# A change to a kernel

A Trainium2 kernel in Tile. Each change is traced through the code before it is run; then its result is given, and at the end why.

## The inputs

From the reference program:

~~~python
D_MODEL = 2048
BATCH = 1
SEQ = 256
DEPTH = 1
D_MIX = D_MODEL
ATTN_WIDTH = D_MIX // 2
SSM_WIDTH = D_MIX - ATTN_WIDTH
DIFF_HEAD_DIM = 64
N_DIFF_HEADS = ATTN_WIDTH // (2 * DIFF_HEAD_DIM)
SSM_GROUP = 16
N_SSM_GROUPS = SSM_WIDTH // SSM_GROUP
SSM_STATE = 64
D_FF = ((8 * D_MODEL) // 3 + 255) // 256 * 256
Q_BLOCK = 128
DT_MIN = 1e-3
DT_MAX = 1e-1
LN_EPS = 1e-5
RMS_EPS = 1e-5
DEEPNORM_ALPHA = (2 * DEPTH) ** 0.25
DEEPNORM_BETA = (8 * DEPTH) ** -0.25
FFN_RES_WEIGHT = 0.5
N_SUBLAYERS = 3
IN_COLS = 3 * ATTN_WIDTH + SSM_WIDTH
kernel_name = 'hymba_style_diffattn_s5_macaron_deepnorm_adaln'
~~~

The reference program's inputs, by name, type and shape:

~~~text
x: float32 [1, 256, 2048]
c: float32 [1, 2048]
w_cond: float32 [1, 2048, 18432]
b_cond: float32 [1, 18432]
ffn1_w1: float32 [1, 2048, 5632]
ffn1_w3: float32 [1, 2048, 5632]
ffn1_w2: float32 [1, 5632, 2048]
w_in: float32 [1, 2048, 4096]
lambda_q1: float32 [1, 64]
lambda_k1: float32 [1, 64]
lambda_q2: float32 [1, 64]
lambda_k2: float32 [1, 64]
subln_g: float32 [1, 128]
ssm_a_re: float32 [1, 64, 64]
ssm_a_im: float32 [1, 64, 64]
ssm_log_dt: float32 [1, 64]
ssm_b_re: float32 [1, 64, 64, 16]
ssm_b_im: float32 [1, 64, 64, 16]
ssm_c_re: float32 [1, 64, 16, 64]
ssm_c_im: float32 [1, 64, 16, 64]
ssm_d: float32 [1, 1024]
glu_w: float32 [1, 1024, 1024]
glu_b: float32 [1, 1024]
w_out: float32 [1, 2048, 2048]
ffn2_w1: float32 [1, 2048, 5632]
ffn2_w3: float32 [1, 2048, 5632]
ffn2_w2: float32 [1, 5632, 2048]
ln_g: float32 [1, 3, 2048]
ln_b: float32 [1, 3, 2048]
~~~

## The kernel

This version passes the check below. Parts that the changes do not touch are left out, as marked.

~~~python
import math
from contextlib import ExitStack
import numpy as np
import concourse.bass as bass
import concourse.tile as tile
from concourse import mybir
from concourse.masks import make_identity
F32 = mybir.dt.float32
F32R = mybir.dt.float32r
I32 = mybir.dt.int32
AF = mybir.ActivationFunctionType
ALU = mybir.AluOpType
AX = mybir.AxisListType
D = 2048
T = 256
F = 5632
NK = D // 128
NF = F // 128
ALPHA = 2.0 ** 0.25
EPS = 1e-5
LAMBDA_INIT = 0.8 - 0.6 * math.exp(0.0)
PIECES = ((0, 16), (16, 16), (32, 12))
NH = 8
NG = 32
NSLAB = 12
GVB = 4
CH = 1024
# ... lines 28 to 34 stand in the diff
R_MX = (0.6, 1.0)
R_F2 = (1.0, 0.4)
R_SW = 72
AFF = (1, 66)
O_AT = (61, 69)
H_AT = 21
AV_AT = (57, 65)
S5_AT = 17
S5_STEP = 4
LOAD_X = 222
Z_AT = (230, 234)
MAGIC = 12582912.0
NEG = -1.0e30
class Later:
    def __init__(self, engine):
        self.engine, self.ops = engine, []
    def __getattr__(self, name):
        def call(out, *a, **k):
# ... lines 53 to 55 left out
            self.ops.append((0.07 + n / 960.0, lambda: getattr(self.engine, name)(out, *a, **k)))
# ... lines 57 to 60 left out
class Job:
    def __init__(self, mm, src, post=None, hold=False):
        self.mm, self.src, self.hold = mm, src, hold
        self.pre, self.post = [], [post] if post else []
def tile_layer(tc, A, out):
    nc = tc.nc
    V, S, PE, SP, GP = nc.vector, nc.scalar, nc.tensor, nc.sync, nc.gpsimd
    with ExitStack() as ctx:
        sb = ctx.enter_context(tc.tile_pool(name="sb", bufs=1))
        ring = ctx.enter_context(tc.tile_pool(name="ring", bufs=2))
        gvp = ctx.enter_context(tc.tile_pool(name="gvp", bufs=2))
        tmp = ctx.enter_context(tc.tile_pool(name="tmp", bufs=2))
# ... lines 73 to 75 left out
        def psum():
            return psp.tile([128, 512], F32, tag="ps", name="ps")
        def slab(name, dt=F32):
            return sb.tile([128, D], dt, tag="slab", name=name, bufs=NSLAB)
        def small(shape, name, bufs=2, dt=F32, tag=None):
            return tmp.tile(shape, dt, tag=tag or name, name=name, bufs=bufs)
        def w1(shape, name):
            return small(shape, name, 5, tag="w1")
        def w2(shape, name):
            return small(shape, name, 3, tag="w2")
# ... lines 86 to 94 left out
        ones = sb.tile([128, 1], F32, tag="ones", name="ones")
        V.memset(ones, 1.0)
# ... lines 97 to 101 left out
        shapes = dict(cT=(NK,), bcT=(9, NK), lngT=(3, NK), lnbT=(3, NK), s5a=(3, NG), s5d=(8,), glub=(8,), sublng=(1,))
        sizes = {k: int(np.prod(v)) for k, v in shapes.items()}
        cst = sb.tile([128, sum(sizes.values())], F32, tag="cst", name="cst")
        SP.dma_start(cst, A["cst"])
        view, o = {}, 0
        for k, v in shapes.items():
            x = cst[:, o:o + sizes[k]]
            view[k] = x.rearrange("p (a b) -> p a b", a=v[0]) if len(v) == 2 else x
            o += sizes[k]
        cT, bcT, lngT, lnbT, s5a, s5d, glub, sublng = (view[k] for k in shapes)
        lamv = w1([128, 4, 64], "lamv")
        SP.dma_start(lamv, A["lamv"].rearrange("(o a) b -> o a b", o=1).to_broadcast([128, 4, 64]))
        sc = sb.tile([128, NK], F32, tag="sc", name="sc")
        S.activation(sc, cT, AF.Silu)
        lam = sb.tile([128, 1], F32, tag="lam", name="lam")
        growD = dram.tile([3, D], F32, tag="growD", name="growD")
        scrA = dram.tile([8, 128, 1024], F32, tag="scrA", name="scrA")
        scrB = dram.tile([8, 128, D], F32, tag="scrB", name="scrB")
        KD = dram.tile([8, 128, 128], F32, tag="KD", name="KD")
        sD = dram.tile([1024, 4, 64], F32, tag="sD", name="sD")
# ... lines 122 to 133 stand in the diff
                rows = A["w_cond"][kt * 128:(kt + 1) * 128]
                if kind == "p":
                    SP.dma_start(t.rearrange("p (b x) -> p b x", b=2), rows[:, blk * D:(blk + 2) * D]
                                 .rearrange("p (b q x) -> p b q x", b=2, q=4)[:, :, i, :])
                else:
                    SP.dma_start(t, rows[:, blk * D + i * 1024:blk * D + (i + 1) * 1024])
                gv_tiles[n] = t
                gv_n["load"] += 1
        def gv_step():
            n = gv_n["done"]
            gv_load(n + GVB)
# ... lines 145 to 164 stand in the diff
                def finish():
                    p, gs, bt = P.pop("p"), GS[blk][:, ks], BT[blk][:, ks]
                    V.scalar_tensor_tensor(out=gs, in0=p[:, 4:8], scalar=1.0, in1=bcT[:, blk + 1, ks],
                                           op0=ALU.add, op1=ALU.add)
                    if blk == 0:
                        V.tensor_tensor(bt, p[:, 0:4], bcT[:, blk, ks], op=ALU.add)
                    else:
                        sub = blk // 3 - 1
                        V.tensor_tensor(bt, lnbT[:, sub, ks], gs, op=ALU.mult)
                        V.tensor_tensor(bt, bt, bcT[:, blk, ks], op=ALU.add)
                        V.tensor_tensor(bt, bt, p[:, 0:4], op=ALU.add)
                        V.tensor_tensor(gs, gs, lngT[:, sub, ks], op=ALU.mult)
                    st["ready", blk, i] = True
                    if ("xT", blk, i) in st:
                        modulate(blk, i)
# ... lines 180 to 182 left out
            sub = blk // 3
            def gate(q):
                def go():
                    p = psum()[0:1, :]
                    PE.matmul(p, ones, a[:, (q % 2) * 512:(q % 2 + 1) * 512], start=True, stop=False,
                              skip_group_check=True)
                    for j in range(4):
                        PE.matmul(p[:, j * 128:(j + 1) * 128], bcT[:, blk, 4 * q + j:4 * q + j + 1], ident,
                                  start=False, stop=j == 3, skip_group_check=True)
                    g = w2([1, 512], "grow")
                    V.tensor_scalar(g, p, 1.0, 1.0 if sub == 1 else 0.5, op0=ALU.add, op1=ALU.mult)
                    GP.dma_start(growD[sub:sub + 1, q * 512:(q + 1) * 512], g)
                    if q == 3:
                        st["ready", blk] = True
# ... lines 197 to 199 left out
        def modulate(blk, q):
            x = st.pop(("xT", blk, q))
            for k in range(4 * q, 4 * q + 4):
                put(kx(st["U"][0], k), kx(st["U"][1], k), x[:, (k % 4) * T:(k % 4 + 1) * T],
                    GS[blk][:, k:k + 1], BT[blk][:, k:k + 1], k % 2)
        pending = []
        def gv_later(n, f):
            pending.append(f)
# ... lines 208 to 211 left out
            stream.later(n, go)
        def gv_until(*key):
            while key not in st:
                if pending:
                    pending.pop(0)()
                else:
                    gv_step()
        def drain():
            st["gv_credit"] += st["gv_rate"]
            while st["gv_credit"] >= 1.0:
                st["gv_credit"] -= 1.0
                if gv_n["done"] < len(gv_order):
                    gv_step()
            st["s5_credit"] = min(st["s5_credit"], st["s5_rate"]) + st["s5_rate"]
            while bg5 and st["s5_credit"] > 0.0:
                cost, f = bg5.pop(0)
                f()
                st["s5_credit"] -= cost
        def drain_s5():
            while bg5:
                bg5.pop(0)[1]()
# ... lines 233 to 237 left out
        def pslab(name):
            return st["ph"].tile([128, D], F32, tag="pslab", name=name)
        def vexp(V, o, x, take, n=NG):
# ... lines 241 to 285 left out
        def cmul(V, ore, oim, ar, ai, br, bi, t1, t2, conj_im=False):
# ... lines 287 to 295 left out
        def s5_prep():
# ... lines 297 to 300 left out
            dt, mag, cs, sn, lr, li, kr, ki, u, v, r4, c4, s4, q1, q2, q3, q4 = (p2() for _ in range(17))
            W = {}
# ... lines 303 to 343 left out
            def quarter(q):
                def load():
# ... lines 346 to 348 left out
            def quarter_ops(q):
                g0 = 8 * q
                def go():
                    B = [v3(W["f"][1][:, 1280:1792], i) for i in range(4)]
# ... lines 353 to 366 left out
            def pads(b):
                def go():
                    X = W["X"][b % 2].rearrange("p (r g j e h) -> p r g j e h", r=2, g=4, j=4, e=2)
# ... lines 370 to 381 left out
            def mats(b):
                def go():
                    X, Fb, est = W["X"][b % 2], W["f"][b % 2], W["est"]
                    for r in range(2):
# ... lines 386 to 389 left out
                        S.copy(est[:, r * 512:(r + 1) * 512], p)
                    S.dma_start(scrA[b, :, 0:1024], est)
                    S.dma_start(scrB[b, :, 0:1280], Fb[:, 0:1280])
                    pk = psum()
                    for g in range(4):
                        for r in range(2):
                            PE.matmul(pk[32 * g:32 * g + 32, 0:128],
# ... lines 397 to 399 left out
                    ks = small([128, 128], "ks", 2)
                    S.copy(ks, pk[:, 0:128])
# ... lines 402 to 404 left out
            def tables(hf):
                g0 = 16 * hf
                def go():
                    if hf == 0:
                        for k in ("a", "b", "f", "X", "est", "dI", "c0"):
                            W.pop(k)
                        W["cs"], W["rt"] = slab("tabc"), slab("tabr")
                    x = W["cs"].rearrange("p (r g c) -> p r g c", r=2, c=64)
# ... lines 413 to 428 left out
                    def store():
                        d = scrB[4 * hf:4 * hf + 4, :, 1280:2048].rearrange("b p (r x) -> p b r x", r=3)
                        for r in range(3):
                            src = W["cs"][:, r * 1024:(r + 1) * 1024] if r < 2 else W["rt"][:, 0:1024]
                            GP.dma_start(d[:, :, r, :], src.rearrange("p (b x) -> p b x", b=4))
                        if hf == 1:
                            W.clear()
# ... lines 436 to 444 left out
                if q < 3:
                    rest += [(0.1, quarter(q + 1)), wait(4.0)]
            rest += [(0.0, tables(0)), wait(3.0), (0.0, tables(1))]
            return first, rest
        def lam_prep():
            pr = w1([128, 2, 64], "lampr")
            V.tensor_tensor(pr, lamv[:, 0:4:2, :], lamv[:, 1:4:2, :], op=ALU.mult)
            sm, ex = small([128, 2], "lams", 1), small([128, 2], "lame", 1)
            V.tensor_reduce(sm, pr, axis=AX.X, op=ALU.add)
            vexp(V, ex, sm, cells(w1([128, 256], "lamc")), 2)
            V.tensor_tensor(lam, ex[:, 0:1], ex[:, 1:2], op=ALU.subtract)
            V.tensor_scalar(lam, lam, LAMBDA_INIT, None, op0=ALU.add)
        class Stream:
            def __init__(self):
# ... lines 459 to 465 stand in the diff
                self.q += jobs
            def load_to(self, k):
                while self.ld < min(k, len(self.q), self.limit):
                    t = ring.tile([128, CH], F32, tag="raw", name="raw", bufs=RAW)
                    src = self.q[self.ld].src
# ... lines 471 to 492 stand in the diff
                    for f in self.due.pop(self.done, []):
                        f()
                    self.done += 1
                    if not j.hold:
                        self.split_to(self.done + AHEAD)
                        drain()
            def flush(self):
                while self.due:
                    for f in self.due.pop(min(self.due)):
                        f()
        stream = Stream()
        def pairs(name):
            return [slab(name + "h", F32R) for _ in range(2)], [slab(name + "l", F32R) for _ in range(2)]
        def kx(tiles, k, t0=0, t1=T):
            return tiles[k // 8][:, (k % 8) * T + t0:(k % 8) * T + t1]
        def put(hi, lo, src, scale, bias, on_act=0):
            f = w1([128, T], "uf")
            S.activation(f, src, AF.Identity, scale=scale, bias=bias)
            if on_act:
                S.copy(hi, f)
            else:
                V.tensor_copy(hi, f)
            V.tensor_tensor(lo, f, hi.bitcast(F32), op=ALU.subtract)
        mid = {}
        def between(k):
            if k in mid:
                mid.pop(k)()
        def form_a(p, hi, lo, UH, UL, k0, first, last):
            for k in range(8):
                w = hi[:, k * 128:(k + 1) * 128]
                PE.matmul(p, w, kx(UH, k0 + k), start=first and k == 0, stop=False)
                PE.matmul(p, w, kx(UL, k0 + k), start=False, stop=False)
            for k in range(8):
                PE.matmul(p, lo[:, k * 128:(k + 1) * 128], kx(UH, k0 + k), start=False, stop=last and k == 7)
        def form_b1(p, hi, lo, AH, AL, k0, t, first, last, c0=0, c1=512):
            ts = slice(t * 128, t * 128 + 128)
            p = p[:, 0:c1 - c0]
            for i in range(2):
                w = hi[:, i * 512 + c0:i * 512 + c1]
                PE.matmul(p, kx(AH, k0 + i, ts.start, ts.stop), w, start=first and i == 0, stop=False, skip_group_check=True)
                PE.matmul(p, kx(AL, k0 + i, ts.start, ts.stop), w, start=False, stop=False, skip_group_check=True)
            for i in range(2):
                PE.matmul(p, kx(AH, k0 + i, ts.start, ts.stop), lo[:, i * 512 + c0:i * 512 + c1],
                          start=False, stop=last and i == 1, skip_group_check=True)
        def form_b(pd, hi, lo, AH, AL, k0, first, last):
            for t, p in enumerate(pd):
                if isinstance(p, tuple):
                    for i in range(2):
                        form_b1(p[i], hi, lo, AH, AL, k0, t, first, last, 256 * i, 256 * i + 256)
                else:
                    form_b1(p, hi, lo, AH, AL, k0, t, first, last)
        def last_block(B, ops, db, sub):
            held = []
            def mk(k0, first, last, src):
                def mm(hi, lo):
                    form_b1(B["pd"][0], hi, lo, *ops(), k0, 0, first, last)
                    held.append((hi, lo, k0))
                    if not last:
                        return
                    residual(0, db, B["pd"][0])
                    ln_token(sub, 0)
                    for j, p in enumerate(B["pd"][1]):
# ... lines 555 to 561 stand in the diff
                return Job(mm, src, hold=True)
            return mk
# ... lines 564 to 582 stand in the diff
            V.bn_aggr(mv, st["st"][t])
            ve, rs = small([128, 1], "ve"), small([128, 1], "rs")
            V.tensor_scalar(ve, mv[:, 1:2], EPS, None, op0=ALU.add)
            sd = small([128, 1], "sd1")
            S.activation(sd, ve, AF.Sqrt)
# ... lines 588 to 609 stand in the diff
            cs = slice(h * 1024, (h + 1) * 1024)
            for x, n in zip(st["gb"], ("lng", "lnb")):
                SP.dma_start(x[:, cs], A[n][sub:sub + 1, cs].to_broadcast([128, 1024]))
# ... lines 613 to 619 stand in the diff
                        ps[k2] = psum()
                    for i in range(2):
                        PE.transpose(ps[k2][:, i * 256 + t * 128:i * 256 + (t + 1) * 128],
                                     st["Y"][t][:, (2 * k2 + i) * 128:(2 * k2 + i + 1) * 128], ident)
                    if t == 1:
                        then(k2, ps[k2])
        def turn_mod(blk):
            def then(k2, p):
                for i in range(2):
                    k = 2 * k2 + i
                    put(kx(st["U"][0], k), kx(st["U"][1], k), p[:, i * T:(i + 1) * T],
                        GS[blk][:, k:k + 1], BT[blk][:, k:k + 1], i)
            return then
        def affine(t, q, last):
            def go():
                gb, bb = st["gb"]
                cs = slice(q * 1024, (q + 1) * 1024)
                Y = st["X"][t][:, cs]
                V.tensor_tensor(Y, Y, gb[:, cs], op=ALU.mult)
                def add():
                    V.tensor_tensor(Y, Y, bb[:, cs], op=ALU.add)
                    if last:
                        st.pop("gb")
# ... lines 643 to 657 stand in the diff
                    if first and ms[0] == 0:
                        B["ko", f] = psum()
                    for a, x in enumerate(ms):
                        p = B["ko", f][:, x * 256:(x + 1) * 256]
                        for k in range(n):
                            between(k0 + k)
                            w = hi[:, (a * n + k) * 128:(a * n + k + 1) * 128]
                            PE.matmul(p, w, kx(st["U"][0], k0 + k), start=first and k == 0 and x == 0, stop=False,
                                      skip_group_check=True)
                            PE.matmul(p, w, kx(st["U"][1], k0 + k), start=False, stop=False, skip_group_check=True)
                    for a, x in enumerate(ms):
                        p = B["ko", f][:, x * 256:(x + 1) * 256]
                        for k in range(n):
                            PE.matmul(p, lo[:, (a * n + k) * 128:(a * n + k + 1) * 128], kx(st["U"][0], k0 + k),
# ... lines 672 to 690 stand in the diff
                else:
                    src = w13[f, m, :, k0 * 128:k1 * 128]
                return Job(mm, src, post if m != 0 else None)
            def up_post(p, slot):
                if slot == 0:
                    st["H"] = pairs("H")
                s, h = w1([128, T], "sg"), w1([128, T], "h")
                hh, hl = kx(st["H"][0], slot), kx(st["H"][1], slot)
                S.activation(s, p[:, 0:256], AF.Silu)
                def mul():
                    V.tensor_tensor(h, s, p[:, 256:512], op=ALU.mult)
                    stream.later(1, hi)
                def hi():
                    S.copy(hh, h)
                    stream.later(1, lo)
                def lo():
                    V.tensor_tensor(hl, h, hh.bitcast(F32), op=ALU.subtract)
                stream.later(1, mul)
            def mk_up(ft, m, h, slot):
                def mm(hi, lo):
                    if m == 0 and h == 0:
                        B["ps"] = psum()
                    form_a(B["ps"][:, m * 256:(m + 1) * 256], hi, lo, *st["U"], 8 * h, h == 0, h == 1)
                def post():
                    up_post(B["ps"], slot)
                return Job(mm, halves(w13[ft, m], h), post if m and h else None)
            def mk_down(pi, db, c, nch, f):
                def mm(hi, lo):
                    if c == 0:
                        B["pd"] = [psum(), (psum(), psum()) if pi == 2 and db == 3 else psum()]
                    form_b(B["pd"], hi, lo, *st["H"], c * 2, c == 0, c == nch - 1)
                def post():
                    cs = slice(db * 512, (db + 1) * 512)
                    if pi == 0 and db == 0:
                        st["Y"] = [slab("Y"), slab("Y")]
                    for t in range(2):
                        p, y = B["pd"][t], st["Y"][t][:, cs]
                        if pi == 0:
                            S.copy(y, p)
                        elif pi == 1:
                            V.tensor_tensor(y, p, y, op=ALU.add)
                        else:
                            residual(t, db, p)
                src = halves(w2[db, f // 4], f // 2 % 2)
                if pi == 2 and db == 3:
                    B["n"] = nch
                    if c >= nch - 4:
                        return tail(c * 2, c == 0, c == nch - 1, src)
                return Job(mm, src, post if c == nch - 1 else None)
            def load_gate():
                gv_until("ready", blk + 2)
                st["G"] = pslab("G")
                GP.dma_start(st["G"], growD[blk // 3:blk // 3 + 1, :].to_broadcast([128, D]))
            def z(t):
                def go():
                    Y, X = st["Y"][t], st["X"][t]
                    V.tensor_tensor(Y, Y, st["G"], op=ALU.mult)
                    stream.later(1, lambda: V.scalar_tensor_tensor(out=Y, in0=X, scalar=ALPHA, in1=Y,
                                                                   op0=ALU.mult, op1=ALU.add))
                    if t == 1:
# ... lines 751 to 766 stand in the diff
            jobs[LOAD_X + 4].post.append(load_gate)
            for t in range(2):
                jobs[Z_AT[t]].post.append(z(t))
            return jobs
        def mixer():
            jobs = []
            M = {}
            def chain(*fs):
                def go(i=0):
                    if fs[i]:
                        fs[i]()
                    if i + 1 < len(fs):
                        stream.later(1, lambda: go(i + 1))
                return go
            def mk_s(t, hf):
                def mm(hi, lo):
                    if hf == 0 and t % 2 == 0:
                        M["ps", t // 2] = psum()
                    M["pt"] = p = M["ps", t // 2][:, (t % 2) * T:(t % 2 + 1) * T]
                    for k in range(8):
                        between(8 * hf + k)
                        w = hi[:, k * 128:(k + 1) * 128]
                        PE.matmul(p, w, kx(st["U"][0], 8 * hf + k), start=hf == 0 and k == 0 and t % 2 == 0,
                                  stop=False, skip_group_check=True)
                        PE.matmul(p, w, kx(st["U"][1], 8 * hf + k), start=False, stop=False, skip_group_check=True)
                    for k in range(8):
                        PE.matmul(p, lo[:, k * 128:(k + 1) * 128], kx(st["U"][0], 8 * hf + k), start=False,
                                  stop=hf == 1 and k == 7, skip_group_check=True)
                def post():
                    s = w1([128, 4, 64], "sT")
                    S.copy(s, M["pt"].rearrange("p (c i) -> p i c", i=4))
                    if t % 2:
                        M.pop(("ps", t // 2))
                    S.dma_start(sD[t * 128:(t + 1) * 128], s)
                    if t % 4 == 3:
                        h = t // 4
                        if h == 0:
                            M["U4"] = slab("U4")
# ... lines 805 to 809 left out
                return Job(mm, halves(A["win_a"][t], hf), post if hf else None)
            def mk_qk(h, which, hf):
                def mm(hi, lo):
                    if hf == 0:
                        M["ps"] = psum()
                    form_a(M["ps"][:, 0:256], hi, lo, *st["U"], 8 * hf, hf == 0, hf == 1)
                def post():
                    if h == 0:
                        M[which] = slab(which)
                    S.copy(M[which][:, h * T:(h + 1) * T], M["ps"][:, 0:256])
                return Job(mm, halves(A["win_a"][8 + 2 * h + (which == "k")], hf), post if hf else None)
            def mk_v(db, c):
                def mm(hi, lo):
                    if c == 0:
                        M["pd"] = [psum(), psum()]
                    form_b(M["pd"], hi, lo, *st["U"], c * 2, c == 0, c == 7)
                def post():
                    if db == 0:
                        M["v"] = slab("v")
                    for t in range(2):
                        S.copy(M["v"][:, t * 1024 + db * 512:t * 1024 + (db + 1) * 512], M["pd"][t])
                return Job(mm, halves(A["win_v"][db, c // 2], c % 2), post if c == 7 else None)
# ... lines 832 to 845 left out
            def s5_batch(b):
                X = {}
# ... lines 848 to 915 left out
            def g_hi(i):
                def go():
                    if i == 0:
                        M["gh"], M["gl"] = [slab("gh", F32R)], [slab("gl", F32R)]
                    cs = slice(i * 1024, (i + 1) * 1024)
                    S.copy(M["gh"][0][:, cs], M["g"][:, cs])
                return go
            def g_lo(i):
                def go():
                    cs = slice(i * 1024, (i + 1) * 1024)
                    V.tensor_tensor(M["gl"][0][:, cs], M["g"][:, cs], M["gh"][0][:, cs].bitcast(F32), op=ALU.subtract)
                return go
            def head(h):
                X = {}
                parts = (slice(0, 128), slice(128, 384))
# ... lines 931 to 961 left out
                def scale():
# ... lines 963 to 1000 left out
                    V.tensor_scalar(X["ve"], M["ssq"][:, 2 * h0:2 * h1], 1.0 / 128.0, EPS, op0=ALU.mult, op1=ALU.add)
# ... lines 1002 to 1008 left out
            def o_norm(h0, h1, base):
                def go():
                    rs = M["rs", base]
# ... lines 1012 to 1016 left out
            def o_turn(h0, h1):
                def go():
# ... lines 1019 to 1026 left out
                    if h1 == NH:
                        M.pop("v")
                return go
            def mk_glu(j):
                def mm(hi, lo):
                    M["ps"] = psum()
                    form_a(M["ps"][:, 0:256], hi, lo, M["gh"], M["gl"], 0, True, True)
                def post():
                    s, h = w1([128, T], "sg"), w1([128, T], "h")
                    if j == 0:
                        M["AH"], M["AL"] = pairs("A")
                    hh, hl = kx(M["AH"], 8 + j), kx(M["AL"], 8 + j)
                    S.activation(s, M["ps"][:, 0:256], AF.Sigmoid, bias=glub[:, j:j + 1])
                    stream.later(1, lambda: V.tensor_tensor(h, s, M["g"][:, j * T:(j + 1) * T], op=ALU.mult))
                    stream.later(2, lambda: S.copy(hh, h))
                    stream.later(3, lambda: V.tensor_tensor(hl, h, hh.bitcast(F32), op=ALU.subtract))
                return Job(mm, halves(A["gluw"][j // 2], j % 2), post)
# ... lines 1044 to 1046 left out
            def mk_o(db, i):
                c = order[i]
                def mm(hi, lo):
                    if i == 0:
                        M["pd"] = [psum(), (psum(), psum()) if db == 3 else psum()]
                    form_b(M["pd"], hi, lo, M["AH"], M["AL"], c * 2, i == 0, i == 7)
                def post():
                    for t in range(2):
                        residual(t, db, M["pd"][t])
                src = halves(A["wout"][db, c // 2], c % 2)
                if db == 3 and i >= 4:
                    return tail(c * 2, False, i == 7, src)
                return Job(mm, src, post if i == 7 else None)
            def load_gate():
                gv_until("ready", 5)
                st["G"] = slab("G")
                GP.dma_start(st["G"], growD[1:2, :].to_broadcast([128, D]))
                st["Y"] = st.pop("X")
                for t in range(2):
                    S.mul(st["Y"][t], st["Y"][t], ALPHA)
            def start_U():
                st.pop("U")
            g08 = small([128, 1], "g08", 1)
            V.tensor_scalar(g08, sublng, 1.0 - LAMBDA_INIT, None, op0=ALU.mult)
            jobs += [mk_s(t, hf) for hf in range(2) for t in range(8)]
            for h in range(NH):
                jobs += [mk_qk(h, w, hf) for w in "qk" for hf in range(2)]
            jobs += [mk_v(db, c) for db in range(2) for c in range(8)]
            jobs += [mk_glu(j) for j in range(8)]
            jobs += [mk_o(db, c) for db in range(4) for c in range(8)]
            for b in range(8):
                if b < 2:
                    jobs[8 + b].pre.append(s5_load(b))
                jobs[S5_AT + S5_STEP * b].pre.append(s5_batch(b))
            e = S5_AT + S5_STEP * 7 + 6
            jobs[e].post.append(load_y)
            jobs[e + 2].post.append(chain(*(gelu(range(2 * i, 2 * i + 2)) for i in range(4)), g_hi(0), g_lo(0), g_hi(1), g_lo(1)))
            for h in range(NH):
                weigh, av = head(h)
                jobs[H_AT + 4 * h].pre.append(weigh)
                jobs[AV_AT[h // 4] + h % 4].pre.append(av)
            jobs[64].post.append(start_U)
            jobs[O_AT[0]].post.append(chain(*o_scale(0, 4), o_norm(0, 4, 0), None, o_turn(0, 2), o_turn(2, 4)))
            jobs[O_AT[1]].post.append(chain(*o_scale(4, 8), o_norm(4, 6, 4), o_norm(6, 8, 4), o_turn(4, 6), None, o_turn(6, 8)))
            jobs[76].post.append(load_gate)
# ... lines 1092 to 1100 stand in the diff
        xT = [slab("xT"), slab("xT")]
        def load_xT(q):
            st["xT", 0, q] = x = xT[q // 2][:, (q % 2) * 1024:(q % 2 + 1) * 1024]
# ... lines 1104 to 1110 stand in the diff
            for h in range(2):
                stream.later(j + 4 * h, lambda h=h: load_affine(sub, new, h))
# ... lines 1113 to 1131 stand in the diff
        def load_x(t, h):
            def go():
                if t == h == 0:
                    st["X"] = [slab("X"), slab("X")]
                cs = slice(h * 1024, (h + 1) * 1024)
                SP.dma_start(st["X"][t][:, cs], A["x"][t * 128:(t + 1) * 128, cs])
            return go
        for i in range(4):
# ... lines 1140 to 1146 stand in the diff
        st["X"] = st["Y"]
        st["U"] = pairs("U")
        turn(range(2), turn_mod(3))
        mid[2] = lambda: turn((2,), turn_mod(3))
        mid[4] = lambda: turn((3,), turn_mod(3))
        for i in range(4):
            stream.later(1 + i, lambda i=i: turn((4 + i,), turn_mod(3)))
        affines(0, slab, AFF[0])
        new_stats()
        st["gv_rate"] = R_MX[0]
        stream.run(R_SW)
        st["gv_rate"] = R_MX[1]
        stream.run(104 - R_SW)
        stream.flush()
# ... lines 1161 to 1163 left out
        st["X"] = st["Y"]
        st["U"] = pairs("U")
        xT = slab("xT")
        def kept(k2, p):
            q = k2 // 2
            S.copy(xT[:, (k2 % 4) * 512:(k2 % 4 + 1) * 512], p)
            if k2 % 2:
                st["xT", 6, q] = xT[:, (q % 2) * 1024:(q % 2 + 1) * 1024]
# ... lines 1172 to 1176 left out
        for i in range(4):
            stream.later(2 + i, lambda i=i: turn((4 + i,), kept))
        affines(1, pslab, AFF[1])
        new_stats()
        st["gv_rate"] = R_F2[0]
        stream.run(32)
        st["gv_rate"] = R_F2[1]
        stream.run(len(parts[2]) - 32 - 24)
        for h in range(2):
            stream.later(2 + 4 * h, lambda h=h: load_affine(2, slab, h))
        stream.run(24)
        stream.flush()
def layout(inp):
# ... lines 1190 to 1193 left out
    o["xT"] = x.T.reshape(NK, 128, T).transpose(1, 0, 2)
    o["cT"] = a["c"][0].reshape(NK, 128).T
    o["w_cond"] = a["w_cond"][0]
    o["bcT"] = a["b_cond"][0].reshape(9, NK, 128).transpose(2, 0, 1)
    o["lng"], o["lnb"] = a["ln_g"][0], a["ln_b"][0]
    o["lngT"] = a["ln_g"][0].reshape(3, NK, 128).transpose(2, 0, 1)
    o["lnbT"] = a["ln_b"][0].reshape(3, NK, 128).transpose(2, 0, 1)
    for i in (1, 2):
        up = [a[f"ffn{i}_w{j}"][0].reshape(NK, 128, NF, 128).transpose(2, 1, 0, 3) for j in (1, 3)]
        o[f"f{i}w13"] = np.stack(up, 1).reshape(NF, 2, 128, D)
        o[f"f{i}w2"] = (a[f"ffn{i}_w2"][0].reshape(NF // 4, 4, 128, 4, 512).transpose(3, 0, 2, 1, 4)
                        .reshape(4, NF // 4, 128, D))
    def cols(w):
        return w.reshape(-1, 128, w.shape[1] // 128, 128).transpose(2, 1, 0, 3)
    def blocks(w):
        return (w.reshape(-1, 4, 128, w.shape[1] // 512, 512).transpose(3, 0, 2, 1, 4)
                .reshape(w.shape[1] // 512, -1, 128, D))
    w = a["w_in"][0]
    q, k, s = (cols(w[:, i:i + 1024]) for i in (0, 1024, 3072))
    o["win_a"] = np.concatenate([s, np.stack([q, k], 1).reshape(16, 128, NK, 128)]).reshape(24, 128, D)
# ... lines 1214 to 1242 left out
~~~

## The check

Each version is built for the chip and then run in the instruction-level simulator with its race detector on. The run must end, and the outputs must be finite and agree with the reference within bounds. A version can fail by a data race, a semaphore race, a deadlock, NaN or inf, wrong values, a read of memory that it has not written, or a refusal by the build. The simulator fills memory that was never written with NaN and refuses most reads of bytes that still belong to an earlier tile. Tile gives a tile its slot at its first write; tiles of one tag take their slots in the order in which the code first writes them, while other ready work may be reordered; a deadlock over slots is found when the kernel is built. The race detector takes semaphore waits and drains, with what follows from them, as order. Queue order serves between TensorE's matmuls and transposes, except in the row-tile case below; on another engine it does not order a compute instruction's write after an earlier compute instruction's read, whatever the distance. It also counts as data races, when nothing orders them, two engines on one PSUM bank and 32-partition quadrant, reads included; two matmuls from different row tiles of one tiling mode into one bank and quadrant; and two Pool instructions in which different Q7 cores both read or both write the same 16 partitions, the cores being counted from each operand's start partition. A wait on an engine's compute instruction covers its earlier compute instructions. Most reads of SBUF or PSUM bytes last written under another tensor's name are refused, padding included.

## Change 1, to the kernel above

~~~diff
--- before.py
+++ after.py
@@ -28,7 +28,9 @@
 DL = 2
 RAW = 4
 AHEAD = 4
-KOP = (0, 4, 8, 12)
+KEEP = ((16, 17, 18, 19), (0, 4, 8, 12))
+KPE = 10
+G0 = 0.9
 UNITS = ([("p", 0, q) for q in range(4)] + [("g", 2, h) for h in range(2)] + [("p", 3, q) for q in range(4)]
          + [("g", 5, h) for h in range(2)] + [("p", 6, q) for q in range(4)] + [("g", 8, h) for h in range(2)])
 R_F1 = (0.5, 0.95, 0.5)
@@ -122,12 +124,12 @@
         yD = dram.tile([1024, 4, 64], F32, tag="yD", name="yD")
         st = {"gv_rate": 0.0, "s5_rate": 0.0, "gv_credit": 0.0, "s5_credit": 0.0}
         gv_order = [(u, kt) for u in UNITS for kt in range(NK)]
-        gv_tiles, gv_n = {}, {"load": 0, "done": 0}
+        gv_tiles, gv_n = {}, {"load": 0, "done": 0, "cap": NK}
         bg5 = []
         GS = {b: small([128, NK], f"gs{b}", 1) for b in (0, 3, 6)}
         BT = {b: small([128, NK], f"bt{b}", 1) for b in (0, 3, 6)}
         def gv_load(k):
-            while gv_n["load"] < min(k, len(gv_order)):
+            while gv_n["load"] < min(k, len(gv_order), gv_n["cap"]):
                 n = gv_n["load"]
                 (kind, blk, i), kt = gv_order[n]
                 t = gvp.tile([128, 1024], F32, tag="gv", name="gv", bufs=GVB)
@@ -145,20 +147,40 @@
             gv_n["done"] += 1
             t = gv_tiles.pop(n)
             u, kt = gv_order[n]
+            w = 1024
+            if n < NK and kt >= KPE:
+                w = 512
+                if kt == KPE:
+                    st["p0"] = psum()
+                for j in range(4, 8):
+                    PE.matmul(st["p0"][:, j:j + 1], t[:, j * 128:(j + 1) * 128], sc[:, kt:kt + 1],
+                              start=kt == KPE and j == 4, stop=False, skip_group_check=True)
+                if kt == NK - 2:
+                    first_sum(range(4, 8))
             if kt == 0:
                 st["acc"] = gvp.tile([128, 1024], F32, tag="acc", name="acc")
                 V.tensor_scalar(st["acc"], t, sc[:, 0:1], None, op0=ALU.mult)
                 return
-            V.scalar_tensor_tensor(out=st["acc"], in0=t, scalar=sc[:, kt:kt + 1], in1=st["acc"],
-                                   op0=ALU.mult, op1=ALU.add)
+            a = st["acc"][:, 0:w]
+            V.scalar_tensor_tensor(out=a, in0=t[:, 0:w], scalar=sc[:, kt:kt + 1], in1=a, op0=ALU.mult, op1=ALU.add)
             if kt == NK - 1:
                 gv_end(u, st.pop("acc"))
+        def first_sum(js):
+            for j in js:
+                PE.matmul(st["p0"][:, j:j + 1], st["acc"][:, j * 128:(j + 1) * 128], ones, start=False, stop=j == 3,
+                          skip_group_check=True)
         def gv_end(u, a):
             kind, blk, i = u
             if kind == "p":
                 ks = slice(4 * i, 4 * i + 4)
                 P = {}
                 def total():
+                    if (blk, i) == (0, 0):
+                        st["acc"] = a
+                        first_sum(range(4))
+                        P["p"] = st.pop("p0")
+                        st.pop("acc")
+                        return
                     P["p"] = psum()
                     for j in range(8):
                         PE.matmul(P["p"][:, j:j + 1], a[:, j * 128:(j + 1) * 128], ones, start=True, stop=True)
@@ -459,7 +481,7 @@
                 self.jobs, self.q, self.raws, self.parts = [], [], {}, {}
                 self.ld = self.sp = self.done = 0
                 self.limit = 10 ** 6
-                self.due = {}
+                self.due, self.owed = {}, []
             def later(self, n, f):
                 self.due.setdefault(self.done + n, []).append(f)
             def add(self, jobs):
@@ -471,22 +493,29 @@
                     SP.dma_start(t if len(src.shape) == 2 else t.rearrange("p (a b) -> p a b", a=src.shape[1]), src)
                     self.raws[self.ld] = t
                     self.ld += 1
-            def split_to(self, k):
+            def split_to(self, k, whole=True):
                 while self.sp < min(k, len(self.q), self.limit):
                     self.load_to(self.sp + 1)
                     raw = self.raws.pop(self.sp)
                     hi = ring.tile([128, CH], F32R, tag="hi", name="hi", bufs=AHEAD)
                     lo = ring.tile([128, CH], F32R, tag="lo", name="lo", bufs=AHEAD)
                     S.copy(hi, raw)
-                    V.tensor_tensor(lo, raw, hi.bitcast(F32), op=ALU.subtract)
+                    self.owed.append((lo, raw, hi))
                     self.parts[self.sp] = (hi, lo)
                     self.sp += 1
+                    if whole:
+                        self.pay()
+            def pay(self):
+                while self.owed:
+                    lo, raw, hi = self.owed.pop(0)
+                    V.tensor_tensor(lo, raw, hi.bitcast(F32), op=ALU.subtract)
                     self.load_to(self.sp + RAW)
             def run(self, n):
                 for _ in range(n):
                     j = self.q[self.done]
                     for f in j.pre:
                         f()
+                    self.pay()
                     j.mm(*self.parts.pop(self.done))
                     for f in j.post:
                         f()
@@ -555,7 +584,7 @@
                         for i, (h, l, k) in enumerate(held):
                             form_b1(p, h, l, *ops(), k, 1, False, i == len(held) - 1, 256 * j, 256 * j + 256)
                         if j == 1:
-                            stream.split_to(stream.done + 2)
+                            stream.split_to(stream.done + 2, False)
                         residual(1, db, p, 256 * j, 256 * j + 256)
                     held.clear()
                     ln_token(sub, 1)
@@ -564,19 +593,19 @@
         def halves(w, h):
             return w[:, h * CH:(h + 1) * CH]
         def newton(o, sd, ve, q):
+            V.tensor_scalar(ve, ve, -0.5, None, op0=ALU.mult)
             V.reciprocal(o, sd)
             V.tensor_tensor(q, o, o, op=ALU.mult)
             V.tensor_tensor(q, q, ve, op=ALU.mult)
-            V.tensor_scalar(q, q, -0.5, 1.5, op0=ALU.mult, op1=ALU.add)
-            V.tensor_tensor(o, o, q, op=ALU.mult)
+            V.scalar_tensor_tensor(out=o, in0=q, scalar=1.5, in1=o, op0=ALU.add, op1=ALU.mult)
         def residual(t, db, p, c0=0, c1=512):
             cs = slice(db * 512 + c0, db * 512 + c1)
             Y = st["Y"][t]
             r = w2([128, 512], "r")[:, 0:c1 - c0]
             V.tensor_tensor(r, p[:, 0:c1 - c0], st["G"][:, cs], op=ALU.mult)
             V.tensor_tensor(Y[:, cs], r, Y[:, cs], op=ALU.add)
-            if c1 == 512:
-                V.bn_stats(st["st"][t][:, db, :], Y[:, db * 512:(db + 1) * 512])
+            for c in range(cs.start, cs.stop, 256):
+                V.bn_stats(st["st"][t][:, c // 256, :], Y[:, c:c + 256])
         def ln_token(sub, t):
             Y = st["Y"][t]
             mv = small([128, 2], "mv")
@@ -588,22 +617,27 @@
             newton(rs, sd, ve, small([128, 1], "q1"))
             if sub == 2:
                 gb, bb = st["gb"]
-                for q in range(2):
-                    cs = slice(q * 1024, (q + 1) * 1024)
+                w = 512 if t else 1024
+                for c in range(0, D, w):
+                    cs = slice(c, c + w)
                     V.scalar_tensor_tensor(out=Y[:, cs], in0=Y[:, cs], scalar=mv[:, 0:1], in1=gb[:, cs],
                                            op0=ALU.subtract, op1=ALU.mult)
                     V.scalar_tensor_tensor(out=Y[:, cs], in0=Y[:, cs], scalar=rs, in1=bb[:, cs],
                                            op0=ALU.mult, op1=ALU.add)
                     SP.dma_start(out[t * 128:(t + 1) * 128, cs], Y[:, cs])
                 return
+            if t == 0:
+                nm = small([128, 1], "nm")
+                V.scalar_tensor_tensor(out=nm, in0=mv[:, 0:1], scalar=-1.0, in1=rs, op0=ALU.mult, op1=ALU.mult)
             def normalise(q):
                 cs = slice(q * 512, (q + 1) * 512)
-                V.tensor_scalar(Y[:, cs], Y[:, cs], mv[:, 0:1], rs, op0=ALU.subtract, op1=ALU.mult)
-            for q in range(4):
-                if t and q:
-                    st["norm", q] = lambda q=q: normalise(q)
+                if t == 0:
+                    S.activation(Y[:, cs], Y[:, cs], AF.Identity, scale=rs, bias=nm)
                 else:
-                    normalise(q)
+                    V.tensor_scalar(Y[:, cs], Y[:, cs], mv[:, 0:1], rs, op0=ALU.subtract, op1=ALU.mult)
+            normalise(0)
+            for q in range(1, 4):
+                st["norm", q, t] = lambda q=q: normalise(q)
         def load_affine(sub, new, h):
             if h == 0:
                 st["gb"] = new("gb"), new("bb")
@@ -613,7 +647,8 @@
         def turn(ks, then):
             ps = {}
             for k2 in ks:
-                st.pop(("norm", k2 // 2), lambda: None)()
+                for t in range(2):
+                    st.pop(("norm", k2 // 2, t), lambda: None)()
             for t in range(2):
                 for k2 in ks:
                     if t == 0:
@@ -643,15 +678,15 @@
                 stream.later(1, add)
             return go
         def new_stats():
-            st["st"] = [small([128, 4, 6], f"st{t}", 1) for t in range(2)]
-        def ffn(w13, w2, blk, PASSES):
+            st["st"] = [small([128, 8, 6], f"st{t}", 1) for t in range(2)]
+        def ffn(w13, w2, blk, passes, tiles, kept):
             jobs = []
             B = {}
             def mk_ko(i, f, m):
-                k0, k1 = PASSES[i]
-                keep = f in KOP
+                k0, k1 = passes[i]
+                keep = f in kept
                 first = i == 0 or not keep
-                last = i == len(PASSES) - 1 or not keep
+                last = i == len(passes) - 1 or not keep
                 n = k1 - k0
                 def mm(hi, lo):
                     ms = (0, 1) if m is None else (m,)
@@ -672,19 +707,19 @@
                                       start=False, stop=last and k == n - 1, skip_group_check=True)
                 def post():
                     if keep:
-                        if i == len(PASSES) - 1:
+                        if i == len(passes) - 1 and f < 16:
                             up_post(B["ko", f], f)
                         return
                     p = B["ko", f]
-                    n = [x for x in range(16) if x not in KOP].index(f)
+                    n = [x for x in range(tiles) if x not in kept].index(f)
                     if i == 0 and n % 4 == 0:
-                        B["sum", n // 4] = slab("kosum") if n // 4 == 2 else pslab("kosum")
+                        B["sum", n // 4] = pslab("kosum") if n // 4 < 2 else slab("kosum")
                     a = B["sum", n // 4][:, n % 4 * 512:(n % 4 + 1) * 512]
                     if i == 0:
                         S.copy(a, p)
                     else:
                         V.tensor_tensor(a, p, a, op=ALU.add)
-                    if i == len(PASSES) - 1:
+                    if i == len(passes) - 1:
                         stream.later(1, lambda: up_post(a, f))
                 if m is None:
                     src = w13[f, :, :, k0 * 128:k1 * 128].rearrange("m p x -> p m x")
@@ -751,16 +786,20 @@
                         st.pop("X")
                 return go
             tail = last_block(B, lambda: st["H"], 3, blk // 3)
-            for i, (k0, k1) in enumerate(PASSES):
+            for i, (k0, k1) in enumerate(passes):
                 n = len(jobs)
-                for f in range(16):
+                for f in range(tiles):
                     jobs += [mk_ko(i, f, m) for m in ((None,) if k1 - k0 == 4 else (0, 1))]
                 jobs[n].pre.append(lambda k0=k0, k1=k1: [gv_until("ready", blk, q) for q in range(k0 // 4, k1 // 4)])
             for pi, (f0, nf) in enumerate(PIECES):
-                for s in range(16 if pi == 0 else 0, nf):
+                n = len(jobs)
+                for s in range(max(0, min(tiles - f0, nf)), nf):
                     for m in range(2):
                         for h in range(2):
                             jobs.append(mk_up(f0 + s, m, h, s))
+                if pi == 1:
+                    for s in range(tiles - f0):
+                        jobs[n + s].post.append(lambda s=s: stream.later(0, lambda: up_post(B["ko", 16 + s], s)))
                 for db in range(4):
                     for c in range(nf // 2):
                         jobs.append(mk_down(pi, db, c, nf // 2, f0 + 2 * c))
@@ -1092,9 +1131,8 @@
             return jobs
         open_phase("ph0")
         fill, rest = s5_prep()
-        lam_prep()
-        parts = [ffn(A["f1w13"], A["f1w2"], 0, [(4 * q, 4 * q + 4) for q in range(4)]), mixer(),
-                 ffn(A["f2w13"], A["f2w2"], 6, [(0, 8), (8, 16)])]
+        parts = [ffn(A["f1w13"], A["f1w2"], 0, [(4 * q, 4 * q + 4) for q in range(4)], 20, KEEP[0]), mixer(),
+                 ffn(A["f2w13"], A["f2w2"], 6, [(0, 8), (8, 16)], 16, KEEP[1])]
         for p in parts:
             stream.add(p)
         st["U"] = pairs("U")
@@ -1104,7 +1142,7 @@
             SP.dma_start(x.rearrange("p (k t) -> p k t", t=T), A["xT"][:, 4 * q:4 * q + 4, :])
         def steps(n):
             for _ in range(n):
-                if gv_n["done"] % NK == 8 and gv_n["done"] < 64:
+                if gv_n["done"] % NK == 8 and NK < gv_n["done"] < 64:
                     load_xT(gv_n["done"] // NK)
                 gv_step()
         def affines(sub, new, j):
@@ -1113,19 +1151,22 @@
                 for t in range(2):
                     stream.later(j + 4 * h + 3 + 2 * t, affine(t, h, h and t))
         stream.limit = 0
-        steps(NK)
-        stream.limit = 10 ** 6
-        stream.load_to(RAW)
+        for n in range(NK):
+            gv_step()
+            if n + GVB == NK:
+                load_xT(0)
+                stream.limit = 10 ** 6
+                stream.load_to(RAW)
+        stream.split_to(1, False)
         stream.flush()
-        steps(2)
+        gv_n["cap"] = len(gv_order)
+        stream.pay()
         stream.split_to(AHEAD)
-        for i in range(64):
-            n = 18 + (i + 1) * 14 // 12 if i < 12 else 32 + i - 11
-            n = min(n, 64)
+        for i in range(80):
+            n = min(64, NK + math.ceil((i + 1) * G0))
             stream.q[i].post.append(lambda n=n: steps(n - gv_n["done"]))
-        stream.run(48)
-        xT.clear()
-        stream.run(16)
+        stream.q[2].post.append(lam_prep)
+        stream.run(80)
         bg5.extend(fill)
         bg5.extend(rest)
         new_stats()
@@ -1140,7 +1181,7 @@
             stream.q[LOAD_X + i].post.append(load_x(i // 2, i % 2))
         st["gv_rate"], st["s5_rate"] = R_F1[:2]
         stream.q[LOAD_X].post.insert(0, lambda: (drain_s5(), st.update(gv_rate=R_F1[2])))
-        stream.run(len(parts[0]) - 64)
+        stream.run(len(parts[0]) - 80)
         stream.flush()
         gv_until("ready", 3, 3)
         open_phase("ph1")
~~~

### Trace

1. Hunks in order.
- Constants: `KOP` becomes `KEEP`; `KPE`, `G0` are new.
- `gv_n["cap"]` bounds the `gv` ring loads.
- `gv_step`: for unit 0 and `kt >= 10`, the right half of the sum goes to PSUM tile `p0`; `first_sum` and `total` finish it.
- Stream: `owed`, `pay`, `split_to(k, whole)`.
- `newton`: two operations fused, `ve` scaled in place.
- `residual`, `new_stats`: statistics per 256 columns, tile `[128, 8, 6]`.
- `ln_token`: t=0 normalised on the Scalar engine with new tile `nm`; keys `("norm", q, t)`.
- `ffn`: `tiles`, `kept`; kept banks 16..19 feed piece 1.
- Prologue: `lam_prep` moves, `xT.clear()` goes, 80 jobs instead of 64.

2. `p0`. At kt=10, j=4 has `start=True`. As the Trainium skill says for PSUM, that clears the bits of the whole bank on the quadrants written, here all four. j=5..7 then find clear bits and overwrite; kt=11..15 add. At kt=14 `first_sum(range(4, 8))` adds `acc[:, 512:1024]`. Does that half hold exactly kt 0..9? From kt=10, `a = st["acc"][:, 0:w]` with w=512, so its last write is kt=9. The kt=15 matmuls follow and add once. Columns 0..3 are first written in `total`, with clear bits, so they overwrite. `finish` reads columns 0..7, all written. Both operands are fp32 in SBUF and output is fp32, legal.

3. Can `st["acc"] = a` in `total` clobber unit 1's accumulator? Unit 1 starts at n=16. `gv_end` for unit 0 runs at n=15, the loop `for n in range(NK)` ends, and `stream.flush()` empties `due` before another `gv_step`. The scheduling of `total` is in left-out lines, but `gv_later` ends in `stream.later(n, go)`, which flush drains. No clobbering occurs.

4. `cap`: at n=12 `gv_load(16)` reaches 16; n=13..15 load nothing. It is lifted after the flush, and n=16 calls `gv_load(20)`, so tile 16 is loaded before its pop.

5. `xT`. `load_xT(0)` is called at n=12, before `finish`, whose `modulate(0, 0)` finds the key; `st["U"]` is already set. Later quarters load at done 24, 40, 56 (`NK < done < 64`). Steps per job are `16 + ceil((i+1)*0.9)`: job 0 gives 17, job 19 gives 34, job 39 gives 52, job 52 gives 64. Passes start at jobs 20, 40, 60 and need 32, 48, 64 steps, so `gv_until` finds the steps done and no load point is skipped.

6. Slabs. Removing `xT.clear()` drops only a list reference; releases depend on accessors, and `modulate` is the last. Non-kept tiles 0..15 make four sums: two `pslab`, two `slab`. Slabs taken by the end of pass 3: U 4, xT 2, sums 2, H 4, which is 12 = `NSLAB` without any reuse. From job 80, xT and the sums are free, leaving U and H as before.

7. Job counts: 4×20 = 80, piece 0 has no ups, 32 downs make 112; piece 1 has 12×4 = 48 ups, 160. The old count was 64+32+64 = 160. `LOAD_X` and `Z_AT` keep their meaning. For FFN 2, `min(16 - f0, nf)` gives starts 16, 0, 0 and no kept carry-over.

8. Kept banks. `B["ko", 16..19]` hold four banks from pass 0 until piece 1. Piece 0 needs two for `pd`, plus one for a condition sum and a short-lived one for S5: about eight. The pool's own lines are left out. Each of those other tiles is evacuated by code that comes before the next use needing its slot, and none waits on the kept ones. No cycle shows.

9. Their use: `jobs[n + s].post` calls `stream.later(0, ...)`, and `run` pops `due[done]` after the posts, so the call is taken in the same trip. s=0 runs at job n and makes the new H; slot 4 posts at n+3, after it. The last readers of the old H are piece 0 downs, earlier in code.

10. Is `w1` (five slots) enough there? At job n+3, `s4` is written with h0, h1, s2 live: four. Then lo0 frees h0, h2 and s3 come while s2 goes: h1, h2, s3, s4 at the end. One slot stays for a background step. Whether an S5 step takes two at once is in left-out lines.

11. `lam_prep` at job 2's post: `lamv` keeps one `w1` slot until then. Intervening `uf` tiles live only within one `put`, so four slots, taken from a free pool, suffice. `lam` is read only in the mixer.

12. Deferred `lo`. `split_to(1, False)` queues one; `pay()` writes it. In `last_block`, sp is d+1, so `split_to(d+2, False)` splits one job, after the held tiles' last matmuls. `run` calls `self.pay()` before the next `j.mm`, so no `lo` is read unwritten. The raw load waits for `pay`, after the raw tile's last reader.

13. `newton`: ve' = -0.5·ve, q = o²·ve', o = (q+1.5)·o: the same value. `ve` is overwritten after the Sqrt read, which Tile orders. Callers in left-out lines pass a finished `sd`.

14. Statistics: full calls write entries 2·db and 2·db+1; half calls write one each. All eight are written for both tokens before `bn_aggr`, with equal counts.

15. Normalise: nm = -mean·rs, and `scale=rs, bias=nm` gives (Y-mean)·rs. q=0 is immediate. `turn` pops q=1..3 for both t: k2=2 at `mid[2]`, k2=4 and 6, in the mixer, at later 1 and 3. `affine` for h=0 comes there from later 4 and for h=1 from 8, after these. `nm`, `mv`, `rs` have two slots each, and one or two live tiles. Sub 2 returns earlier with 512-wide pieces covering 2048.

16. Space grows by about 200 bytes per partition for the statistics and `nm`; small.

17. Weighing: nothing followed to a failure. The remaining risks are slot deadlocks (step 8 in PSUM, step 10 in `w1`) resting on unseen lines. The riskiest new access is the shared bank `p0`, closed by `start=kt == KPE and j == 4`. The forecast is a pass.

Verdict before the run: it passes the check (chance of passing: 82 in 100).

### Result

The version passed the check.

## Why change 1 passed

A near version deadlocked:

~~~text
DeadlockException: Deadlock detected!
Tile raw_4168 (needed by I-4169, InstDMACopy from kernel.py::493) is waiting for a slot of tag 'raw' (without tag= or offset=, a tile's tag is its name) of pool 'ring' (bufs=4); all of that tag's slots are held by raw_3958, raw_3999, raw_4060, raw_4108.
Tile h_4067 (needed by I-4161, InstTensorTensor from kernel.py::736) is waiting for a slot of tag 'w1' of pool 'tmp' (bufs=5); all of that tag's slots are held by h_3968, h_4029, sg_4066, sg_4122, sg_4149.
If the tiles on a line above must be live at the same time, raise bufs= for their tag or give some of them another tag.
  line 1280, in kernel: with tile.TileContext(nc) as tc:
~~~

From that version to this one:

~~~diff
--- before.py
+++ after.py
@@ -502,13 +502,13 @@
                     S.copy(hi, raw)
                     self.owed.append((lo, raw, hi))
+                    self.parts[self.sp] = (hi, lo)
+                    self.sp += 1
                     if whole:
                         self.pay()
-                    self.parts[self.sp] = (hi, lo)
-                    self.sp += 1
+            def pay(self):
+                while self.owed:
+                    lo, raw, hi = self.owed.pop(0)
+                    V.tensor_tensor(lo, raw, hi.bitcast(F32), op=ALU.subtract)
                     self.load_to(self.sp + RAW)
-            def pay(self):
-                for lo, raw, hi in self.owed:
-                    V.tensor_tensor(lo, raw, hi.bitcast(F32), op=ALU.subtract)
-                self.owed.clear()
             def run(self, n):
                 for _ in range(n):
@@ -800,5 +800,5 @@
                 if pi == 1:
                     for s in range(tiles - f0):
-                        jobs[n + s].pre.append(lambda s=s: up_post(B["ko", 16 + s], s))
+                        jobs[n + s].post.append(lambda s=s: stream.later(0, lambda: up_post(B["ko", 16 + s], s)))
                 for db in range(4):
                     for c in range(nf // 2):
~~~

The tightest place is tag `w1` of pool `tmp`, `bufs=5`, when the kept tiles 16 to 19 enter piece 1. Slots 0 to 3 start at jobs n to n+3, and slot 4's own `up_post` also falls at n+3.

The passing line `stream.later(0, lambda: up_post(B["ko", 16 + s], s))` puts each start at the end of the due list. At n+3, sg4 joins h0, h1 and sg2. Then lo0 releases h0, `mul` writes h2 and releases sg2, and only then sg3 comes: h1, h2, sg3, sg4. At n+4, h4 is the fifth, and lo1 releases h1 before h3.

The near version used `pre`. There sg3 is written before n+3's due list and sg4 in its post, so h0, h1, sg2, sg3 and sg4 fill the five slots. Its due list then has slot 2's `mul` ahead of lo0, so h2 needs a sixth slot. This matches the message: h_4067 waits behind two h and three sg tiles. The wait of raw_4168 is likely a consequence: its load comes later in the code, and in this trip `whole` is true, so in both versions `load_to` follows the subtraction that last reads the raw tile.

The check gives the rule that same-tag tiles take slots in code order of first write. The message shows h_3968, which is h0, still held, so lo0 did not run ahead of the waiting `mul`.

On a chip. No chip run of this version is shown, and a pass in the simulator leaves that open.

The trace in hindsight. The forecast was right. Step 10 picked the deciding place, and its count at n+3 is correct. Its "One slot stays for a background step" holds where `drain()` runs, at the end of that trip, but its count stops there: at n+4, slot 4's `mul` runs first, and h1, h2, sg3, sg4 and h4 fill all five slots. The next write, h3, fits because sg4 and then h1 are released before it.

Two details of the trace are wrong without effect on the forecast. Step 15's "512-wide pieces" is true of t=1 only: by `w = 512 if t else 1024`, t=0 takes 1024. Step 6 says that removing `xT.clear()` drops a list reference, but the removal keeps it; the release depends on accessors either way. Step 9 noted that the call runs "in the same trip" but not that its place after lo0 and `mul` matters.

Step 8's bank total, step 10's S5 question and step 3's schedule of `total` rested on left-out lines. The pass settles the slot doubts in PSUM and `w1` for this build.

To carry over. When a change starts extra multi-step chains on a shared tile tag, list the live tiles in code order through the trips where the new chains meet the old ones, and check whether each first write comes before or after the release it needs.
